# A change to a kernel

A Trainium2 kernel in Tile for eight cores. Each change is traced through the code before it is run; then its result is given, and at the end why.

## The inputs

From the reference program:

~~~python
D_MODEL = 1024
BATCH = 1
SEQ = 256
DEPTH = 2
HEAD_DIM = 64
N_ATTN_HEADS = D_MODEL // HEAD_DIM
N_DIFF_HEADS = N_ATTN_HEADS // 4
DIL_GROUPS = ((128, 1), (512, 4), (2048, 16))
HEADS_PER_DIL = (N_ATTN_HEADS - N_DIFF_HEADS) // len(DIL_GROUPS)
N_DIL_HEADS = HEADS_PER_DIL * len(DIL_GROUPS)
DIL_WIDTH = N_DIL_HEADS * HEAD_DIM
DIFF_QK_DIM = HEAD_DIM // 2
DIFF_QK_WIDTH = N_DIFF_HEADS * 2 * DIFF_QK_DIM
DIFF_V_WIDTH = N_DIFF_HEADS * HEAD_DIM
ATTN_IN_WIDTH = 3 * DIL_WIDTH + 2 * DIFF_QK_WIDTH + DIFF_V_WIDTH
ATTN_SPLITS = [DIL_WIDTH, 2 * DIL_WIDTH, 3 * DIL_WIDTH,
               3 * DIL_WIDTH + DIFF_QK_WIDTH, 3 * DIL_WIDTH + 2 * DIFF_QK_WIDTH]
BLOCK = 128
HGRN_HEADS = 8
HGRN_EXPAND = 128
HGRN_FORGET_DIM = HGRN_HEADS * HGRN_EXPAND
HGRN_VDIM = D_MODEL // HGRN_HEADS
HGRN_CHUNK = 64
HGRN_IN_WIDTH = 2 * HGRN_FORGET_DIM + 2 * D_MODEL
D_FF = 2816
N_EXPERTS = 8
TOP_K = 2
D_FF_EXPERT = 3584
N_EVEN = (DEPTH + 1) // 2
N_ODD = DEPTH // 2
def setup_float32(seed: int = 0) -> dict:
    key = jax.random.key(0)
    ks = iter(jax.random.split(key, 40))
    nrm = lambda shape, scale: jax.random.normal(next(ks), shape, F32) * scale
    gain = lambda shape: 1.0 + nrm(shape, 0.02)
    D, E, O = D_MODEL, N_EVEN, N_ODD
    return {
        "x": nrm((BATCH, SEQ, D), 1.0),
        "attn_norm": gain((E, D)),
        "attn_w_in": nrm((E, D, ATTN_IN_WIDTH), D ** -0.5),
        "dil_q_gain": gain((E, HEAD_DIM)),
        "dil_k_gain": gain((E, HEAD_DIM)),
        "diff_q_gain": gain((E, DIFF_QK_DIM)),
        "diff_k_gain": gain((E, DIFF_QK_DIM)),
        "diff_lambda_q1": nrm((E, DIFF_QK_DIM), 0.1),
        "diff_lambda_k1": nrm((E, DIFF_QK_DIM), 0.1),
        "diff_lambda_q2": nrm((E, DIFF_QK_DIM), 0.1),
        "diff_lambda_k2": nrm((E, DIFF_QK_DIM), 0.1),
        "diff_out_gain": gain((E, HEAD_DIM)),
        "attn_w_out": nrm((E, D, D), D ** -0.5),
        "ffn_norm": gain((E, D)),
        "ffn_w_gate": nrm((E, D, D_FF), D ** -0.5),
        "ffn_w_up": nrm((E, D, D_FF), D ** -0.5),
        "ffn_w_down": nrm((E, D_FF, D), D_FF ** -0.5),
        "hgrn_norm": gain((O, D)),
        "hgrn_w_in": nrm((O, D, HGRN_IN_WIDTH), D ** -0.5),
        "hgrn_lb_logits": nrm((DEPTH, HGRN_FORGET_DIM), 0.5),
        "hgrn_out_gain": gain((O, HGRN_VDIM)),
        "hgrn_w_out": nrm((O, D, D), D ** -0.5),
        "moe_norm": gain((O, D)),
        "moe_w_router": nrm((O, D, N_EXPERTS), D ** -0.5),
        "moe_w_gate": nrm((O, N_EXPERTS, D, D_FF_EXPERT), D ** -0.5),
        "moe_w_up": nrm((O, N_EXPERTS, D, D_FF_EXPERT), D ** -0.5),
        "moe_w_down": nrm((O, N_EXPERTS, D_FF_EXPERT, D), D_FF_EXPERT ** -0.5),
    }
def setup_float32(seed=0):
    import zlib
    import numpy as np
    out = dict(_drawn_inputs(seed))
    spreads = {}
    factors = {'dil_q_gain': 3.86,
     'dil_k_gain': 2.762,
     'diff_q_gain': 3.966,
     'diff_k_gain': 3.127,
     'diff_lambda_q1': 2.787,
     'diff_lambda_k1': 8.0,
     'diff_out_gain': 2.781,
     'hgrn_out_gain': 2.766,
     'ffn_norm': 3.067,
     'moe_norm': 3.418}
    for name, (base, spread) in spreads.items():
        noise = np.random.default_rng([zlib.crc32(name.encode()), seed]).standard_normal(out[name].shape)
        drawn = base * np.exp(spread * noise) if base else spread * noise
        out[name] = __import__('jax').numpy.asarray(drawn.astype(out[name].dtype))
    for name, factor in factors.items():
        out[name] = (out[name] * factor).astype(out[name].dtype)
    return out
def setup_inputs():
    return {k: jnp.asarray(v).astype(jnp.bfloat16) for k, v in setup_float32(0).items()}
~~~

## The kernel

This version passes the check below. Parts that the changes do not touch are left out, as marked.

~~~python
import contextlib
import math
import numpy as np
import ml_dtypes
import concourse.bass as bass
from concourse import mybir
from concourse.kernels.custom_comms.mesh import tile_mesh_allgather_device, tile_mesh_alltoall_device
F32 = mybir.dt.float32
F16 = mybir.dt.float16
BF = mybir.dt.bfloat16
I32 = mybir.dt.int32
U16 = mybir.dt.uint16
AF = mybir.ActivationFunctionType
ALU = mybir.AluOpType
AX = mybir.AxisListType
ALL = ("core_a", "core_b", "hbm")
RG = [list(range(8))]
EPS = 1e-6
LAM_INIT = 0.8 - 0.6 * math.exp(-0.3 * 0)
def input_shard_spec():
    return {
        "attn_w_out": (None, None, ALL),
# ... lines 23 to 35 left out
BIG = 1e30
def const_tables():
    slopes = 2.0 ** (-8.0 * (np.arange(16) + 1.0) / 16)
    par = np.zeros((8, 128, 16), np.float32)
    for r in range(8):
        h = r // 2
        for slot, hd in enumerate((h, 8 + h, 4 + h, 12 + h)):
            par[r, :, slot] = -slopes[hd]
        par[r, :, 4 + r] = 1.0
        par[r, :, 12] = 128.0 if r % 2 else 1e32
    c = np.arange(16)
    t = np.arange(256)
# ... lines 48 to 57 left out
    def __init__(self, base, size):
        self.o, self.end = base, base + size
    def __call__(self, nbytes):
        o = self.o
        self.o += (nbytes + 31) // 32 * 32
        assert self.o <= self.end, (self.o, self.end)
        return o
SZ = {F32: 4, F16: 2, BF: 2, I32: 4}
def kernel(tc, ins, outs):
# ... lines 67 to 73 left out
    TOTAL = P_SZ + X_SZ + E1_SZ + E2_SZ + GU_SZ
# ... lines 75 to 79 left out
    with tc.sbuf_pool(name="sb", bufs=1) as pool, nc.allow_low_precision("fp16 activations"), nc.allow_non_contiguous_dma("weights"), contextlib.ExitStack() as es, tc.manual_schedule(engines={mybir.EngineType.PE, mybir.EngineType.Activation, mybir.EngineType.DVE, mybir.EngineType.SP}):
        def T(b, name, shape, dt):
            n = SZ[dt]
            for s in shape[1:]:
                n *= s
            return pool.tile(shape, dt, name=name, offset=b(n))
# ... lines 86 to 155 left out
        def colload(t, c, ap, p0, n):
            g.dma_start(out=t[p0:p0 + n, c:c + 1], in_=ap.rearrange("o d -> d o"))
# ... lines 158 to 179 left out
        def wload(out_, in_, probe, units=4):
            todo.append((out_, in_, probe, units))
        def pump(upto=None, hold=None):
            while todo and (upto is None or issued[0] < upto):
                out_, in_, probe, units = todo.pop(0)
                nc.sync.dma_start(out=out_, in_=in_)
                probes.append((probe, units))
                issued[0] += 1
                while sum(u for _, u in probes) >= 16:
                    nc.sync.value_load(probes.pop(0)[0])
            if hold is not None:
                nc.sync.value_load(hold.bitcast(I32))
# ... lines 192 to 197 left out
        def kload(t, src, n):
            for h in range(4):
                wload(t[:, 2 * h:2 * h + 2, :], src.rearrange("(k p) f -> p k f", p=128)[:, 2 * h:2 * h + 2, :], t[0:1, 2 * h + 1, n - 2:n].bitcast(I32), 3 if n < 512 else 4)
        kload(wfg, ins["ffn_w_gate"][0], 352)
        kload(wfu, ins["ffn_w_up"][0], 352)
# ... lines 203 to 213 left out
        def load_gu(b):
            pair = []
            for j, src in enumerate((mg, mu)):
                t = pool.tile([128, 8, 512], BF, name=f"wgu{b}_{j}", offset=GU0 + (2 * b + j) * 8192)
                kload(t, src[:, b * 512:(b + 1) * 512], 512)
                pair.append(t)
            wgu.append(pair)
        wdn = []
        def load_dn(n):
            for i in range(len(wdn), len(wdn) + n):
                off = E20 + i * 2048 if i < 12 else E10 + (i - 12) * 2048 if i < 24 else GU0 + (i - 24) * 2048
                t = pool.tile([128, 4, 256], BF, name=f"wdn{i}", offset=off)
                f0, c0 = i % 7 * 512, i // 7 * 256
                wload(t[:], md[f0:f0 + 512, c0:c0 + 256].rearrange("(k p) d -> p k d", p=128), t[0:1, 3, 254:256].bitcast(I32))
                wdn.append(t)
        for b in range(4):
            load_gu(b)
# ... lines 231 to 240 left out
        wps = psW.tile([128, 256], F32, name="wps")
        def warm(n):
            for _ in range(n):
                nc.tensor.matmul(wps[:], lhsT=wz[:, 0:128], rhs=wz[:], start=True, stop=True)
        def table(func):
            s.activation(tdum[0:1, 1:2], tdum[0:1, 0:1], func)
# ... lines 247 to 250 left out
        with tc.psum_pool(name="psA", bufs=1, reuse_waits="tile") as ps:
# ... lines 252 to 266 left out
            for i in range(2):
                pt = ps.tile([128, 8, 128], BF, name=f"ptx{i}", tag=f"b{i}")
# ... lines 269 to 281 left out
            for i in range(2):
                s.activation(junk[:, 0:1024], xt[i][:], AF.Square, accum_out=ssx[:, bass.ds((ahalf if i == 0 else 1 - ahalf), 1)])
            bias = T(bA, "bias", [128, 4, 256], F32)
            ebt = T(bA, "ebt", [128, 2], F32)
            rsx = T(bA, "rsx", [128, 2], F32)
            s.activation(rsx[:], ssx[:], AF.Sqrt, scale=1.0 / 1024, bias=epsc[:])
            pq = ps.tile([128, 256], F32, name="pq", tag="b2")
            pk = [ps.tile([128, n], F32, name=f"pk{i}", tag=("b3", "b0", "b1")[i]) for i, n in enumerate((256, 128, 128))]
            pv = [ps.tile([128, 256], F32, name=f"pv{t}", tag=("b4", "b2")[t]) for t in range(2)]
            def proj(o, t, s0, s1, c0, first, last):
                for z, hx in enumerate((hi, lo)):
                    for k in range(8):
                        nc.tensor.matmul(o[:, c0:c0 + (s1 - s0) * 64], lhsT=hx[:, k, t * 128:(t + 1) * 128], rhs=wqkv[:, k, s0:s1, :], start=first and k + z == 0, stop=last and k + z == 8)
                        if s0 == 0 and z == 0:
                            warm(1)
            nst = [T(bA, f"nst{i}", [128, 5], F32) for i in range(3)]
            sqs = [T(bA, f"sqs{i}", [128, 256], F32) for i in range(2)]
            xn = [T(bA, f"xn{i}", [128, 256], F32) for i in range(3)]
            def norm(i, src, h0, h1, mid=lambda: None):
                c0, c1 = h0 * 64, (h1 * 64 if h1 < 5 else 256)
                sq = sqs[i % 2]
                n = nst[i]
# ... lines 304 to 327 left out
            def gains():
                v.tensor_copy(gqb[0:64, 1:2], gqb[0:64, 0:1])
                v.tensor_copy(gkb[0:64, 1:2], gkb[0:64, 0:1])
                v.tensor_scalar(gcol[:], gqb[:], 0.125, None, ALU.mult)
                v.tensor_copy(gk32[:], gkb[:])
                v.tensor_scalar(gcol[64:128, 1:2], gqb[64:128, 1:2], 32.0 ** -0.5, None, ALU.mult)
                v.tensor_tensor(gcol[:], gcol[:], gk32[:], ALU.mult)
            def mkbias(i):
                v.tensor_scalar(bias[:, i, :], dist[:], par[:, i:i + 1], None, ALU.mult)
# ... lines 337 to 339 left out
            pqT = ps.tile([128, 2, 128], F32, name="pqT", tag="b5")
# ... lines 341 to 352 left out
            def vproj(n):
                for t, z, k in vlist[:n]:
                    nc.tensor.matmul(pv[t][:], lhsT=(hi, lo)[z][:, k, t * 128:(t + 1) * 128], rhs=wqkv[:, k, 8:12, :], start=k + z == 0, stop=k + z == 8)
                del vlist[:n]
# ... lines 357 to 359 left out
            pkT = ps.tile([128, 2, 256], F32, name="pkT", tag="b6")
            def vscale(t):
                v.tensor_scalar(vs[:, t, :], pv[t][:], rsx[:, t:t + 1], None, ALU.mult)
# ... lines 363 to 369 left out
            sA = ps.tile([128, 512], F32, name="sA", tag="b0")
            sB = ps.tile([128, 256], F32, name="sB", tag="b3")
            sD = [ps.tile([128, 256], F32, name=f"sD{i}", tag=("b5", "b1")[i]) for i in range(2)]
# ... lines 373 to 395 left out
            Z = T(bA, "Z", [128, 3], F32)
# ... lines 397 to 416 left out
            pp4 = [ps.tile([128, 2, 128], F32, name=f"ppt{b}", tag=("b5", "b1", "b6", "b0")[b]) for b in range(4)]
            PT = T(Bump(hi_off, 4096), "PT", [128, 8, 128], F16)
            pm = [ps.tile([128, 128], F32, name=f"pm{f}", tag=("b3", "b4")[f]) for f in range(2)]
            pm2 = [None]
            pd = ps.tile([128, 128], F32, name="pd", tag="b2")
# ... lines 422 to 424 left out
            def pvm(b):
                f, g2 = b // 2, b % 2
                if b == 2:
                    pm2[0] = ps.tile([128, 128], F32, name="pm2", tag="b0")
                for t in range(2):
                    nc.tensor.matmul((pm2[0] if b == 2 else pm[f])[g2 * 64:(g2 + 1) * 64, :], lhsT=vs[:, t, b * 64:(b + 1) * 64], rhs=PT[:, 2 * b + t, :], start=t == 0, stop=t == 1)
            def ptm(b):
                for t in range(2):
                    o = (0, 512, 256)[b] + t * 128
                    nc.tensor.matmul(pp4[b][:, t, :], lhsT=Pm[:, o:o + 128], rhs=dg[:], start=True, stop=True)
# ... lines 435 to 458 left out
        def send_h(ph_, gc, h, hall, ss_in, upto):
# ... lines 460 to 462 left out
            pr = psS.tile([128, 2], F32, name="pssr", tag="prs")
# ... lines 464 to 472 left out
        def rstd_token(ss_in):
            v.tensor_reduce(rtok[:], ss_in[:].rearrange("p r t -> p t r"), AX.X, ALU.add)
            s.activation(rtok[:], rtok[:], AF.Sqrt, bias=epsc[:], scale=1.0 / 1024)
            v.reciprocal(rtok[:], rtok[:])
        def bcast_mm(ps_tile, col_, scr):
            v.tensor_copy(scr[:], col_[:].unsqueeze(2).to_broadcast([128, 2, 128]))
            for t in range(2):
                nc.tensor.matmul(ps_tile[:, t * 128:(t + 1) * 128], lhsT=scr[:, t, :], rhs=id32, start=True, stop=True)
# ... lines 481 to 493 left out
        if True:
            with tc.psum_pool(name="psO", bufs=1, reuse_waits="tile") as ps:
                po = ps.tile([128, 256], F32, name="po")
# ... lines 497 to 505 left out
            with tc.psum_pool(name="psF", bufs=1, reuse_waits="tile") as ps:
                FT = [(0, 128), (128, 128), (256, 96)]
# ... lines 508 to 514 left out
                prs = psS.tile([128, 256], F32, name="prs", tag="prs")
                pgt = []
                for i, (f0, fn) in enumerate(FT):
                    pg = [ps.tile([128, 256], F32, name=f"pg{i}{j}", tag=f"g{2 * (i % 2) + j}") for j in range(2)]
                    for j, w in enumerate((wfg, wfu)):
                        for k in range(8):
                            nc.tensor.matmul(pg[j][0:fn, :], lhsT=w[:, k, f0:f0 + fn], rhs=hallB[:, k, :], start=k == 0, stop=k == 7)
                        if i == 0 and j == 0:
                            bcast_mm(prs, rtok, rex)
                            s.activation(rstd[:], prs[:], AF.Copy)
                    t = gu[i % 2]
                    v.tensor_tensor(t[0][0:fn, :], pg[0][0:fn, :], rstd[0:fn, :], ALU.mult)
                    s.activation(sil[i % 2][0:fn, :], t[0][0:fn, :], AF.Silu)
                    v.tensor_tensor(t[1][0:fn, :], pg[1][0:fn, :], rstd[0:fn, :], ALU.mult)
                    v.tensor_tensor(hid[0:fn, i, :], sil[i % 2][0:fn, :], t[1][0:fn, :], ALU.mult)
                snd = T(bE2, "snd", [128, 8, 256], F16)
                pd2 = [ps.tile([128, 2, 256], F32, name=f"pd2{i}", tag=f"g{i}") for i in (2, 3, 0, 1)]
                def fdown(b, i0, i1):
                    for i in range(i0, i1):
                        for j in range(2):
                            f0, fn = FT[i]
                            d = 2 * b + j
                            nc.tensor.matmul(pd2[b][:, j, :], lhsT=wfd[0:fn, i, d * 128:(d + 1) * 128], rhs=hid[0:fn, i, :], start=i == 0 and j == 0, stop=i == 2 and j == 1)
                fdown(0, 0, 2)
                fdown(1, 0, 2)
# ... lines 540 to 551 left out
                pr2 = ps.tile([128, 256], F32, name="pr2", tag="g0")
# ... lines 553 to 557 left out
            with tc.psum_pool(name="psH", bufs=1, reuse_waits="tile") as ps:
# ... lines 559 to 568 left out
                pg2 = ps.tile([128, 128], F32, name="pg2", tag="t3")
# ... lines 570 to 576 left out
                prs = psS.tile([128, 256], F32, name="prs2", tag="prs")
                pp = {a: ps.tile([128, 256], F32, name=f"pp{a}", tag=f"pp{a}") for a in (1, 0, 3)}
# ... lines 579 to 581 left out
                def proj(a):
                    for k in range(8):
                        nc.tensor.matmul(pp[a][:], lhsT=whi[:, k, a, :], rhs=hallB[:, k, :], start=k == 0, stop=k == 7)
# ... lines 585 to 592 left out
                pvh = ps.tile([128, 2, 128], F32, name="pvh", tag="t1")
# ... lines 594 to 601 left out
                G = T(bH, "G", [128, 4, 2, 32], F32)
                R = T(bH, "R", [128, 4, 2, 32], F32)
# ... lines 604 to 618 left out
                def bc(t, b):
                    return t[:, :, b, 31:32].to_broadcast([128, 4, 32])
                KT = T(bH, "KT", [128, 4, 2, 32], F32)
                QT = T(bH, "QT", [128, 4, 2, 32], F32)
                QE = T(bH, "QE", [128, 4, 2, 32], F16)
                QV = T(bH, "QV", [128, 3, 64], F16)
                KS = T(bH, "KS", [128, 4, 2, 32], F16)
# ... lines 626 to 638 left out
                v.tensor_tensor(KT[:], k4, R[:], ALU.mult)
                v.tensor_tensor(KT[:, :, 0, :], KT[:, :, 0, :], bc(G, 0), ALU.mult)
                v.tensor_tensor(QT[:, :, 0, :], QT[:, :, 0, :], bc(R, 0), ALU.mult)
                v.tensor_tensor(KS[:].rearrange("p a b c -> p a (b c)"), KTf, G[:, :, 1, 31:32].to_broadcast([128, 4, 64]), ALU.mult)
                v.tensor_tensor(nrm[3][:], pp[3][:], rstd[:], ALU.mult)
                psc2 = ps.tile([128, 2, 64], F32, name="psc2", tag="t2")
                pks = ps.tile([128, 2, 128], F16, name="pks", tag="t3")
                for c in range(4):
                    nc.tensor.matmul(psc2[(c % 2) * 64:(c % 2) * 64 + 64, c // 2, :], lhsT=KTf[:, c, :], rhs=QTf[:, c, :], start=True, stop=True)
                for t in range(2):
                    nc.tensor.transpose(pks[:, t, :], KS[:].rearrange("p a b c -> p (a b c)")[:, t * 128:(t + 1) * 128], id16[:])
                kst = T(bH, "kst", [128, 2, 128], F16)
                s.activation(kst[:], pks[:], AF.Copy)
                s.activation(sig[3][:], nrm[3][:], AF.Sigmoid)
                table(AF.Sqrt)
                v.copy_predicated(PTm[:], cmask.rearrange("p (a b) -> p a b", a=2).bitcast(U16), psc2[:])
                S16 = T(bH, "S16", [128, 3, 128], F16)
                pka = ps.tile([128, 2, 128], F32, name="pka", tag="t1")
                pkb = ps.tile([128, 128], F32, name="pkb", tag="pp1")
                kvt = {0: pka[:, 0, :], 2: pka[:, 1, :], 1: pkb[:]}
                for c in (0, 2, 1):
                    r0 = (c % 2) * 64
                    nc.tensor.matmul(kvt[c], lhsT=kst[r0:r0 + 64, c // 2, :], rhs=vh[r0:r0 + 64, c // 2, :], start=True, stop=True)
                v.tensor_copy(S16[:, 2, :], pkb[:])
                v.tensor_copy(S16[:, 0:2, :], pka[:])
                po2 = [ps.tile([128, 2, 64], F32, name=f"po{i}", tag=("pp0", "t2")[i]) for i in range(2)]
                so = T(bH, "so", [128, 256], BF)
                so4 = so[:].rearrange("p (a b c) -> p a b c", a=2, b=2)
                for c in (0, 2, 1, 3):
                    r0 = (c % 2) * 64
                    nc.tensor.matmul(po2[c % 2][:, c // 2, :], lhsT=vh[r0:r0 + 64, c // 2, :], rhs=PTm[r0:r0 + 64, c // 2, :], start=c < 2, stop=False)
                for c, kv, qe in ((1, 0, QEf[:, 1, :]), (2, 1, QEf[:, 2, :]), (2, 0, QV[:, 0, :]), (3, 2, QEf[:, 3, :]), (3, 1, QV[:, 1, :]), (3, 0, QV[:, 2, :])):
                    nc.tensor.matmul(po2[c % 2][:, c // 2, :], lhsT=S16[:, (0, 2, 1)[kv], :], rhs=qe, start=False, stop=kv == 0 and c >= 2)
                s.activation(so4[:, :, 0, :], po2[0][:], AF.Square)
                s.activation(so4[:, :, 1, :], po2[1][:], AF.Square)
                warm(3)
                pso = ps.tile([128, 2], F32, name="pso", tag="t1")
                for t in range(2):
                    nc.tensor.matmul(pso[:, t:t + 1], lhsT=so[:, t * 128:(t + 1) * 128], rhs=onesb[:, 0:1], start=True, stop=True)
                warm(4)
                ro = T(bH, "ro", [128, 2], F32)
                s.activation(ro[:], pso[:], AF.Sqrt, bias=epsc[:], scale=1.0 / 128)
                sg = T(bH, "sg", [128, 256], F32)
                sg4, sig4 = (x_[:].rearrange("p (a b c) -> p a b c", a=2, b=2) for x_ in (sg, sig[3]))
                v.reciprocal(ro[:], ro[:])
                prb = ps.tile([128, 256], F32, name="prb", tag="pp1")
                bcast_mm(prb, ro, rex)
                for i in range(2):
                    v.scalar_tensor_tensor(sg4[:, :, i, :], sig4[:, :, i, :], col[:, 3:4], po2[i][:], ALU.mult, ALU.mult)
                os_ = T(bP, "os", [128, 256], F16)
                v.tensor_tensor(os_[:], sg[:], prb[:], ALU.mult)
                pump(64, os_[0:1, 0:2])
                tile_mesh_allgather_device(tc, hallA[:], os_[:], "R p f -> S p R f", replica_groups=RG, stream="a")
                load_dn(12)
                ph = ps.tile([128, 256], F32, name="ph", tag="t1")
                phT = [ps.tile([128, 128], F32, name=f"phT{t}", tag=("t2", "t3")[t]) for t in range(2)]
                pl = ps.tile([128, 2, 8], F32, name="pl", tag="pp0")
                hgT = hgs[:].rearrange("p (t d) -> p t d", t=2)
                plw = T(bP, "plw", [128, 18], F32)
                for t in range(2):
                    nc.tensor.matmul(phT[t][:], lhsT=hown[1][:, t * 128:(t + 1) * 128], rhs=id32, start=True, stop=False)
                nc.tensor.matmul(ph[:], lhsT=id32, rhs=hown[1][:], start=True, stop=False)
                def h2T(t):
                    for r in range(8):
                        nc.tensor.matmul(phT[t][:], lhsT=hallA[:, r, t * 128:(t + 1) * 128], rhs=who[:, r, :], start=False, stop=r == 7)
                warm(10)
                for r in range(8):
                    nc.tensor.matmul(ph[:], lhsT=who[:, r, :], rhs=hallA[:, r, :], start=False, stop=r == 7)
                v.tensor_scalar(hg32[:], ph[:], col[:, 2:3], None, ALU.mult)
                h2T(0)
                h2T(1)
                for t in range(2):
                    nc.tensor.matmul(pl[:, t, :], lhsT=hg32[:, t * 128:(t + 1) * 128], rhs=idw[:, 128:136], start=True, stop=True)
                v.tensor_tensor(hgT[:, 0, :], phT[0][:], g2row[:], ALU.mult)
                s.activation(rex[:, 0, :], phT[0][:], AF.Square, accum_out=plw[:, 16:17])
                v.tensor_tensor(hgT[:, 1, :], phT[1][:], g2row[:], ALU.mult)
                v.tensor_copy(plw[:, 0:16].rearrange("p (t e) -> p t e", t=2), pl[:])
                s.activation(rex[:, 1, :], phT[1][:], AF.Square, accum_out=plw[:, 17:18])
                for t in range(2):
                    s.activation(h3t[:, t, :], phT[t][:], AF.Copy)
            bM = Bump(X0, X_SZ)
            hidm = T(bM, "hidm", [128, 28, 256], BF)
            xe = [T(bM, f"xe{k}", [128, 2, 256], BF) for k in range(4)]
            sel_off = bM.o
            sel = T(bM, "sel", [128, 2, 256], BF)
            selg = T(bM, "selg", [128, 2, 256], BF)
            sg2 = T(bM, "sg2", [128, 2, 256], BF)
            hallT = hallB[:].rearrange("p (t r) d2 -> p t r d2", t=2).rearrange("p t r (q d) -> p t (r q) d", q=2)
            sst_.close()
            ps = sst_.enter_context(tc.psum_pool(name="psM", bufs=1, reuse_waits="tile"))
            pgs = [ps.tile([128, 2, 256], F32, name=f"pgm{i}") for i in range(4)]
            if True:
                pump(69, plw[0:1, 17:18])
                with tc.collective(replica_groups=RG, shared_outs=[hallT, L9[:]], sems=2, stream="b") as cc:
                    i0 = cc.remote_dma_broadcast_einops(L9[:], plw[:], remote_sem=cc.sems[0], repeat="R p f -> S p R f")
                    i1 = cc.remote_dma_broadcast_einops(hallT, hgT, remote_sem=cc.sems[1], repeat="R p t d -> S p t R d")
                    cc.wait_inc(cc.sems[0], i0, acquire=[L9[:]])
                    cc.wait_inc(cc.sems[1], i1, acquire=[hallT])
                pxr = [ps.tile([128, 2, 256], F32, name=f"pxr{i}", tag=f"r{i}") for i in range(2)]
                for p_ in pgs + pxr:
                    for j in range(2):
                        nc.tensor.matmul(p_[:, j, :], lhsT=wz[:, 0:128], rhs=wz[:], start=True, stop=True)
                lg = mm[:, 0:16].rearrange("p (t e) -> p t e", t=2)
                v.tensor_reduce(mm[:, 0:18], L9[:].rearrange("p r f -> p f r"), AX.X, ALU.add)
                s.activation(rtok[:], mm[:, 16:18], AF.Sqrt, bias=epsc[:], scale=1.0 / 1024)
                table(AF.Silu)
                pump()
                L = mm[:, 20:36].rearrange("p (a b) -> p a b", a=2)
                M8 = mm[:, 36:52].rearrange("p (a b) -> p a b", a=2)
                t16 = mm[:, 52:68].rearrange("p (a b) -> p a b", a=2)
                own, gate, rt, rtr = mm[:, 68:70], mm[:, 70:72], mm[:, 72:74], mm[:, 74:76]
                pos = mm[:, 76:79]
                v.tensor_tensor(t16, lg, par[:, 4:12].unsqueeze(1).to_broadcast([128, 2, 8]), ALU.mult)
                v.max(M8[:, 0, :], lg[:, 0, 0:8])
                v.tensor_reduce(own, t16, AX.X, ALU.add)
                v.max(M8[:, 1, :], lg[:, 1, 0:8])
                rtb = T(bP, "rtb", [128, 2], BF)
                v.tensor_tensor(rtb[:], own, M8[:, :, 1], ALU.is_ge)
                v.tensor_tensor(rt, own, M8[:, :, 1], ALU.is_ge)
                ppos = ps.tile([128, 4], F32, name="ppos", tag="tr")
                nc.tensor.matmul(ppos[:, 0:1], lhsT=triU, rhs=rtb[:, 0:1], start=True, stop=True)
                nc.tensor.matmul(ppos[:, 1:2], lhsT=onesb[:], rhs=rtb[:, 0:1], start=True, stop=False)
                nc.tensor.matmul(ppos[:, 1:2], lhsT=triU, rhs=rtb[:, 1:2], start=False, stop=True)
                nc.tensor.matmul(ppos[:, 2:3], lhsT=onesb[:], rhs=rtb[:, 0:1], start=True, stop=False)
                nc.tensor.matmul(ppos[:, 2:3], lhsT=onesb[:], rhs=rtb[:, 1:2], start=False, stop=True)
                v.reciprocal(rtok[:], rtok[:])
                v.tensor_tensor(rtr, rt, rtok[:], ALU.mult)
                v.tensor_scalar(cnti[:, 0:1], ppos[0:1, 2:3], 1.0, 256.0, ALU.max, ALU.min)
                v.tensor_copy(pos, ppos[:, 0:3])
                warm(8)
                one = nc.tensor.to_reg(1)
                for t in range(2):
                    v.tensor_scalar(sel[:, t, :], ctab[:, 128:384], pos[:, t:t + 1], rtr[:, t:t + 1], ALU.is_equal, ALU.mult)
                ve, vn = {}, {}
                for e in (v, s):
                    vn[e] = e.value_load(cnti[0:1, 0:1], min_val=1, max_val=256)
                    ve[e] = [e.shape_register(i) for i in range(2)]
                    e.move_shape(ve[e], [[(256, 2), (1, vn[e])], [(1, vn[e])]])
                nreg = nc.tensor.value_load(cnti[0:1, 0:1], min_val=1, max_val=256)
                sr, sr2 = [nc.tensor.shape_register(i) for i in range(2)]
                nc.tensor.move_shape([sr], [[(one, nreg), (one, one), (one, one), (one, one)]])
                for k2 in range(4):
                    pxe = pxr[k2] if k2 < 2 else pgs[k2]
                    for j in range(2):
                        k = 2 * k2 + j
                        for t in range(2):
                            nc.tensor.matmul(pxe[:, j, :].shape_from_register(sr), lhsT=hallT[:, t, k, :], rhs=sel[:, t, :].shape_from_register(sr), start=t == 0, stop=t == 1)
                    if k2 % 2 == 0:
                        v.tensor_copy(xe[k2][:].shape_from_register(ve[v][0]), pxe[:].shape_from_register(ve[v][0]))
                    else:
                        s.activation(xe[k2][:].shape_from_register(ve[s][0]), pxe[:].shape_from_register(ve[s][0]), AF.Copy)
                nc.tensor.move_shape([sr2], [[(one, ((nreg + 127) >> 8) * 127 + 1), (one, one), (one, one), (one, one)]])
                vw = {}
                for e in (v, s):
                    vw[e] = e.shape_register(2)
                    e.move_shape([vw[e]], [[(1, ((vn[e] + 127) >> 8) * 127 + 129)]])
                warm(3)
                v.tensor_tensor(mm[:, 80:82], M8[:, :, 0], M8[:, :, 1], ALU.add)
                v.scalar_tensor_tensor(mm[:, 82:84], own, 2.0, mm[:, 80:82], ALU.mult, ALU.subtract)
                v.tensor_tensor(mm[:, 82:84], mm[:, 82:84], rtok[:], ALU.mult)
                s.activation(gate, mm[:, 82:84], AF.Tanh, scale=0.5)
                v.tensor_scalar(gate, gate, 0.5, 0.5, ALU.mult, ALU.add)
                v.tensor_tensor(gate, gate, rt, ALU.mult)
                for t in range(2):
                    v.tensor_scalar(selg[:, t, :], ctab[:, 128:384], pos[:, t:t + 1], gate[:, t:t + 1], ALU.is_equal, ALU.mult)
        if True:
            NB = 4
            silm = [T(bP, f"silm{i}", [128, 256], BF) for i in range(2)]
            for t_ in silm:
                g.memset(t_[:], 0.0)
            for f in range(28):
                pg = pgs[f % NB]
                b, fo = f // 4, (f % 4) * 128
                order = [(j, k) for j in range(2) for k in range(8)] if f else [(j, 2 * k2 + i) for k2 in range(4) for j in range(2) for i in range(2)]
                for m, (j, k) in enumerate(order):
                    nc.tensor.matmul(pg[:, j, :].shape_from_register(sr), lhsT=wgu[b][j][:, k, fo:fo + 128], rhs=xe[k // 2][:, k % 2, :].shape_from_register(sr), start=m == 0 or (f > 0 and k == 0), stop=m == 15 or (f > 0 and k == 7))
                s.activation(silm[f % 2][:].shape_from_register(ve[s][1]), pg[:, 0, :].shape_from_register(ve[s][1]), AF.Silu)
                v.tensor_tensor(hidm[:, f, :], silm[f % 2][:], pg[:, 1, :], ALU.mult)
                if f == 3:
                    load_dn(4)
                    pump()
                    nc.tensor.matmul(wps[:, 0:8], lhsT=id16[:], rhs=hallA[:, 0, 0:8], start=True, stop=True)
                if f == 4:
                    for i in range(2):
                        v.tensor_scalar(idp[:, i, :], idb, par[:, 10 + i:11 + i], None, ALU.mult)
            pst = ps.tile([128, 2, 256], BF, name="pst", tag="tr")
            for t in range(2):
                for st in range(2):
                    nc.tensor.transpose(pst[:, st, t * 128:(t + 1) * 128], selg[:, t, st * 128:(st + 1) * 128], idb)
            v.tensor_copy(sg2[:], pst[:])
            PARTS = ((0, 1, 2, 3), (4, 5), (6, 7))
            bS = Bump(X0 + 14336, 4096)
            sndm = [T(bS, f"sndm{i}", [128, 8, 2, 16 * len(d_)], F16) for i, d_ in enumerate(PARTS)]
            bY = Bump(sel_off, 2048)
            yT = [T(bY, f"yT{i}", [128, 256], BF) for i in range(2)]
            ys = [T(bY, f"ys{i}", [128, 2, 128], BF) for i in range(2)]
            bR, bF = Bump(hallA_off, 4096), Bump(hallB_off, 4096)
            rcv = [T(bR, f"rcv{i}", [128, 8, 32 * len(d_)], F16) for i, d_ in enumerate(PARTS)]
            fin = [T(bF, f"fin{i}", [128, 2, 8, 16 * len(d_)], BF) for i, d_ in enumerate(PARTS)]
            fo_ = [T(bP, f"fo{i}", [128, 2, 16 * len(d_)], BF) for i, d_ in enumerate(PARTS)]
            for i in range(2):
                g.memset(yT[i][:], 0.0)
                g.memset(ys[i][:], 0.0)
            def down(d, f0=0, f1=28):
                py = pgs[d % 2][:, 0, :]
                for f in range(f0, f1):
                    nc.tensor.matmul(py.shape_from_register(sr), lhsT=wdn[d // 2 * 7 + f // 4][:, f % 4, d % 2 * 128:d % 2 * 128 + 128], rhs=hidm[:, f, :].shape_from_register(sr), start=f == 0, stop=f == 27)
                if f1 == 28:
                    if d == 7:
                        s.activation(yT[1][:].shape_from_register(ve[s][1]), py.shape_from_register(ve[s][1]), AF.Copy)
                    else:
                        v.tensor_copy(yT[d % 2][:].shape_from_register(ve[v][1]), py.shape_from_register(ve[v][1]))
            ptrs = [ps.tile([128, 2, 128], F32, name=f"ptr{i}", tag=("tr", "r1")[i]) for i in range(2)]
            for p_ in ptrs:
                nc.tensor.matmul(p_[:, 1, :], lhsT=wz[:, 0:128], rhs=wz[:, 0:128], start=True, stop=True)
            def wide(ap, st):
                return ap.shape_from_register(sr2) if st else ap
            def slotmajor(d):
                ptr = ptrs[d % 2]
                for st in range(2):
                    nc.tensor.matmul(wide(ptr[:, st, :], st), lhsT=yT[d % 2][:, st * 128:(st + 1) * 128], rhs=wide(idb, st), start=True, stop=True)
                o_, i_ = [a[:].rearrange("p s j -> p (s j)").shape_from_register(vw[v if d == 7 else s]) for a in (ys[d % 2], ptr)]
                if d == 7:
                    v.tensor_copy(o_, i_)
                else:
                    s.activation(o_, i_, AF.Copy)
            def residual(d):
                for t in range(2):
                    nc.tensor.matmul(pgs[2 + d % 2][:, 0, t * 128:(t + 1) * 128], lhsT=idp[:, d - 6, :], rhs=h3t[:, t, :], start=t == 0, stop=False)
            def scatter(d):
                psc3 = pgs[2 + d % 2]
                i = 0 if d < 4 else d // 2 - 1
                ns = 8 // len(PARTS[i])
                s0 = (d - PARTS[i][0]) * ns
                o = sndm[i][:, s0:s0 + ns, :, :]
                P_ = [psc3[:, 0, t * 128:(t + 1) * 128] for t in range(2)]
                for t in range(2):
                    for st in range(2):
                        nc.tensor.matmul(wide(P_[t], st), lhsT=sg2[:, st, t * 128:(t + 1) * 128], rhs=wide(ys[d % 2][:, st, :], st), start=d < 6 and st == 0, stop=(d < 6 or t == 1) and st == 1)
                if d < 6:
                    for t in range(2):
                        v.scalar_tensor_tensor(o[:, :, t, :], h3t[:, t, :].rearrange("p (s j) -> p s j", s=ns), par[:, 4 + d:5 + d], P_[t].rearrange("p (s j) -> p s j", s=ns), ALU.mult, ALU.add)
                else:
                    o_, i_ = o.rearrange("p s t j -> p t s j"), psc3[:, 0, :].rearrange("p (t s j) -> p t s j", t=2, s=ns)
                    if d == 6:
                        v.tensor_copy(o_, i_)
                    else:
                        s.activation(o_, i_, AF.Copy)
            def send(i):
                tile_mesh_alltoall_device(tc, rcv[i][:], sndm[i][:].rearrange("p s t j -> p s (t j)"), replica_groups=RG, stream=f"x{i}")
            def finish(i):
                n = 32 * len(PARTS[i])
                pr3 = ps.tile([128, 128], F32, name="pr3", tag="r0")
                for r in range(8):
                    nc.tensor.matmul(pr3[:, 0:n], lhsT=id16[:], rhs=rcv[i][:, r, :], start=r == 0, stop=r == 7)
                v.tensor_copy(fo_[i][:].rearrange("p t j -> p (t j)"), pr3[:, 0:n])
                tile_mesh_allgather_device(tc, fin[i][:], fo_[i][:], "R p t j -> S p t R j", replica_groups=RG, stream=f"y{i}")
                c0, c1 = PARTS[i][0] * 128, (PARTS[i][-1] + 1) * 128
                nc.sync.dma_start(out=out[0].rearrange("(t p) d -> p t d", p=128)[:, :, c0:c1], in_=fin[i][:].rearrange("p t r j -> p t (r j)"))
            for d in range(6):
                down(d)
                if d >= 1:
                    slotmajor(d - 1)
                if 2 <= d < 5:
                    scatter(d - 2)
            down(6, 0, 16)
            scatter(3)
            send(0)
            slotmajor(5)
            scatter(4)
            down(7, 0, 16)
            scatter(5)
            send(1)
            down(6, 16, 24)
            down(7, 16, 20)
            down(6, 24, 28)
            down(7, 20, 28)
            residual(6)
            slotmajor(6)
            residual(7)
            slotmajor(7)
            scatter(6)
            scatter(7)
            send(2)
            for i in range(3):
                finish(i)
            sst_.close()
~~~

## The check

Each version is built for the chip and then run in the instruction-level simulator with its race detector on. The run must end, and the outputs must be finite and agree with the reference within bounds. A version can fail by a data race, a semaphore race, a deadlock, NaN or inf, wrong values, a read of memory that it has not written, or a refusal by the build. The simulator fills memory that was never written with NaN and refuses most reads of bytes that still belong to an earlier tile. Tile gives a tile its slot at its first write; tiles of one tag take their slots in the order in which the code first writes them, while other ready work may be reordered; a deadlock over slots is found when the kernel is built.

## Change 1, to the kernel above

~~~diff
--- before.py
+++ after.py
@@ -836,9 +836,10 @@
             rcv = [T(bR, f"rcv{i}", [128, 8, 32 * len(d_)], F16) for i, d_ in enumerate(PARTS)]
             fin = [T(bF, f"fin{i}", [128, 2, 8, 16 * len(d_)], BF) for i, d_ in enumerate(PARTS)]
             fo_ = [T(bP, f"fo{i}", [128, 2, 16 * len(d_)], BF) for i, d_ in enumerate(PARTS)]
-            for i in range(2):
-                g.memset(yT[i][:], 0.0)
-                g.memset(ys[i][:], 0.0)
+            ys.append(silm[0][:].rearrange("p (s j) -> p s j", s=2))
+            yi = [0, 1, 0, 2, 0, 1, 0, 1]
+            for t_ in (*yT, *ys[0:2]):
+                g.memset(t_[:], 0.0)
             def down(d, f0=0, f1=28):
                 py = pgs[d % 2][:, 0, :]
                 for f in range(f0, f1):
@@ -857,7 +858,7 @@
                 ptr = ptrs[d % 2]
                 for st in range(2):
                     nc.tensor.matmul(wide(ptr[:, st, :], st), lhsT=yT[d % 2][:, st * 128:(st + 1) * 128], rhs=wide(idb, st), start=True, stop=True)
-                o_, i_ = [a[:].rearrange("p s j -> p (s j)").shape_from_register(vw[v if d == 7 else s]) for a in (ys[d % 2], ptr)]
+                o_, i_ = [a[:].rearrange("p s j -> p (s j)").shape_from_register(vw[v if d == 7 else s]) for a in (ys[yi[d]], ptr)]
                 if d == 7:
                     v.tensor_copy(o_, i_)
                 else:
@@ -874,7 +875,7 @@
                 P_ = [psc3[:, 0, t * 128:(t + 1) * 128] for t in range(2)]
                 for t in range(2):
                     for st in range(2):
-                        nc.tensor.matmul(wide(P_[t], st), lhsT=sg2[:, st, t * 128:(t + 1) * 128], rhs=wide(ys[d % 2][:, st, :], st), start=d < 6 and st == 0, stop=(d < 6 or t == 1) and st == 1)
+                        nc.tensor.matmul(wide(P_[t], st), lhsT=sg2[:, st, t * 128:(t + 1) * 128], rhs=wide(ys[yi[d]][:, st, :], st), start=d < 6 and st == 0, stop=(d < 6 or t == 1) and st == 1)
                 if d < 6:
                     for t in range(2):
                         v.scalar_tensor_tensor(o[:, :, t, :], h3t[:, t, :].rearrange("p (s j) -> p s j", s=ns), par[:, 4 + d:5 + d], P_[t].rearrange("p (s j) -> p s j", s=ns), ALU.mult, ALU.add)
@@ -895,24 +896,16 @@
                 tile_mesh_allgather_device(tc, fin[i][:], fo_[i][:], "R p t j -> S p t R j", replica_groups=RG, stream=f"y{i}")
                 c0, c1 = PARTS[i][0] * 128, (PARTS[i][-1] + 1) * 128
                 nc.sync.dma_start(out=out[0].rearrange("(t p) d -> p t d", p=128)[:, :, c0:c1], in_=fin[i][:].rearrange("p t r j -> p t (r j)"))
-            for d in range(6):
-                down(d)
-                if d >= 1:
-                    slotmajor(d - 1)
-                if 2 <= d < 5:
-                    scatter(d - 2)
-            down(6, 0, 16)
-            scatter(3)
-            send(0)
-            slotmajor(5)
-            scatter(4)
-            down(7, 0, 16)
-            scatter(5)
-            send(1)
-            down(6, 16, 24)
-            down(7, 16, 20)
-            down(6, 24, 28)
-            down(7, 20, 28)
+            after = {(2, 0): [(slotmajor, 0)], (2, 1): [(slotmajor, 1), (scatter, 0)], (2, 2): [(scatter, 1)],
+                     (4, 0): [(slotmajor, 2)], (4, 1): [(slotmajor, 3), (scatter, 2)],
+                     (6, 0): [(slotmajor, 4)], (6, 1): [(slotmajor, 5), (scatter, 4)],
+                     (6, 3): [(scatter, 3), (send, 0)], (6, 4): [(scatter, 5), (send, 1)]}
+            for d in (0, 2, 4, 6):
+                for c in range(7):
+                    down(d, 4 * c, 4 * c + 4)
+                    down(d + 1, 4 * c, 4 * c + 4)
+                    for fn, i in after.get((d, c), ()):
+                        fn(i)
             residual(6)
             slotmajor(6)
             residual(7)
~~~

### Trace

1. The diff, hunk by hunk.
 - Setup: `ys` gains a third entry, a view of `silm[0]` as [128, 2, 128]. `yi = [0, 1, 0, 2, 0, 1, 0, 1]` is new. The gpsimd memsets now cover `yT[0..1]` and `ys[0..1]` in another order.
 - `slotmajor`: its destination becomes `ys[yi[d]]`.
 - `scatter`: its moving operand becomes `ys[yi[d]][:, st, :]`.
 - Schedule: the `down` calls become pairs (d, d+1) in seven chunks of four f. `slotmajor`, `scatter` and `send` are hung on the `after` dictionary. PSUM touched: `pgs[0..3]` and `ptrs` (tags "tr", "r1"). No tag or shape is new.

2. Legality and space of the new operand. `silm` is `T(bP, ..., [128, 256], BF)`, 512 bytes per partition. The view splits 256 into 2 x 128, which is `ys`'s shape and dtype. `a[:]` on it is a slice of an access pattern, and the rearrange merges steps 128 and 1 back into one run of 256, so the one-dimension `vw` register fits as it does on `ys[0]`. ACT writes SBUF and PE reads SBUF. Nothing is allocated, and the slice `ys[0:2]` keeps the view out of the memset.

3. Does `silm[0]` hold bytes that spoil d=3? It was zeroed by `g.memset(t_[:], 0.0)` and then overwritten on even f by the Silu, last at f=26, so its content is stale rather than unwritten. The extent of `slotmajor`'s write decides.
 - `vw` is `((vn + 127) >> 8) * 127 + 129`. For vn=1 to 128 the shift gives 0, so 129 columns; for vn=129 to 256 it gives 1, so 256 columns.
 - `scatter` reads st=0 in full, columns 0 to 127. For st=1 it reads through `sr2`, `((nreg + 127) >> 8) * 127 + 1`: 1 column (128), or 128 columns (128 to 255).
 - Written 129 against read 0..128, and written 256 against read 0..255: the extents match in both cases, so no stale Silu value is read.
 - The source `ptr` is covered too: st=0 gets 128 columns and st=1 gets 1 or 128 by the same `sr2`.

4. Does the zero tail of `yT` survive? `down` writes only vn columns of `yT`. The rest comes from `g.memset` over `yT`, still present, and vn never changes between pairs. The lhsT `yT[:, 128:256]` is therefore initialised and finite. The memsets overwrite `sel`/`selg` memory (`bY = Bump(sel_off, 2048)`); the `selg` transposes precede them in the code, and Tile makes the first writes of `yT` and `ys` wait until the tiles written earlier on their bytes have had their last use.

5. Does anything still use `silm[0]` when d=3 writes it? The last reader is the f=26 `v.tensor_tensor(hidm[:, f, :], silm[f % 2][:], ...)`. The ACT write of `slotmajor(3)` is to the same tile through a view, so Tile makes it wait for that DVE read. `hidm[:, 26, :]` must also exist before `down(0, 24, 28)` reads it, far earlier than chunk (4, 1). Nothing printed writes `silm[0]` afterwards; `fo_` follows it in `bP` at a higher offset.

6. Lifetimes of `ys`, in the new order.
 - (2,0): slotmajor(0) to ys[0]. (2,1): slotmajor(1) to ys[1], scatter(0) reads ys[0]. (2,2): scatter(1) reads ys[1].
 - (4,0): slotmajor(2) to ys[0]. (4,1): slotmajor(3) to ys[2], scatter(2) reads ys[0].
 - (6,0): slotmajor(4) to ys[0]. (6,1): slotmajor(5) to ys[1], scatter(4) reads ys[0]. (6,3): scatter(3) reads ys[2]. (6,4): scatter(5) reads ys[1].
 - Tail: slotmajor(6) to ys[0], slotmajor(7) to ys[1], then scatters 6 and 7.
 With `d % 2`, slotmajor(5) would have replaced d=3's data before its late scatter; `yi[3] = 2` prevents that. Every scatter reads its own d.

7. Lifetimes of `yT`. `yT[0]` is written at the end of chunk 6 of pair 0 and read by slotmajor(0) at (2,0), before d=2 writes it at (2,6). d=2 is read at (4,0) before d=4 writes at (4,6); d=4 at (6,0) before d=6 at (6,6). The odd side is the same one chunk later: (2,1), (4,1), (6,1). For d=7 the writer is ACT, and slotmajor(7) reads after it. All eight d reach `f1 == 28` at c=6, since 4*6+4 = 28.

8. Can interleaved accumulation lose partial sums? The Trainium skill's PSUM page says a first matmul clears the written-bits of its whole 2 KiB bank on the quadrants it writes. `pgs[0]` and `pgs[1]` are [128, 2, 256] F32, 2048 bytes, one bank each. `start=f == 0` fires once per d, only in that d's own bank. Between chunks, PE writes go to `ptrs` or `pgs[2]`/`pgs[3]`, which are other tiles in other banks. The order of f inside each group stays 0..27, so the sums are unchanged.

9. The scatter banks. Even d uses `pgs[2]`, odd d `pgs[3]`. Scatter(3) and scatter(5) share `pgs[3]`: the second's first matmul must wait for the two `scalar_tensor_tensor` reads of the first, a dependency inside one tile. In one bank, t=1's start clears t=0's bits only after t=0's two matmuls are done. For d=6 and 7 `residual` starts with t=0 and the later matmuls use start=False: t=1 finds clear bits and overwrites, then the scatters add. Scatter(4) and scatter(5) are read out before `residual` by the same tile tracking.

10. Could in-order queues cycle? At (2,0) PE issues the new pair's chunk, which waits for DVE to copy `pgs[0]` and `pgs[1]`; those copies wait for earlier matmuls and for the memsets of `yT`, also earlier in the code. slotmajor(0) then needs DVE's `yT[0]`, already queued. ACT's copy follows its matmuls, and scatter(0) follows after (2,1). At (6,4) scatter(5) needs DVE reads queued at (6,3). Every wait points to earlier code, so no cycle appears. Tags "tr", "r1" and "r0" keep their first-write order: `ptrs` are written by the warm matmuls before the loop, `pr3` only in `finish`.

11. The sends. send(0) needs d=0..3, complete after scatter(3) at (6,3); send(1) needs 4 and 5, complete at (6,4). Both follow in code order, and send(2) is unchanged. `sndm` lies over `xe`, whose last readers are the f=27 gate/up matmuls, ahead of any scatter. Streams x0, x1, x2 are issued in the old order.

12. Weights and names. `wdn[d // 2 * 7 + f // 4]` is used as 0..6, 7..13, 14..20, 21..27, tile c for both members of a pair, with loads complete by `pump()` at f==3 in issue terms and tracked per tile. The loop rebinds `fn`, `i` and `c`; `fdown`, which sets its own `fn`, has already run, `send` and `finish` take `i` as a parameter, and `scatter` sets its own `i`.

13. Weighing. No fault was found. The riskiest new access is scatter(3)'s read of `ys[2]`, the stale Silu buffer. It is closed by `vw`'s 129 or 256 columns covering `sr2`'s 1 or 128, and by `yi[3] = 2` keeping it until (6,3). The remaining doubt is how the builder takes the sliced view with a shape register. The forecast is that the version passes.

Verdict before the run: it passes the check (chance of passing: 88 in 100).

### Result

The version passed the check.

## Why change 1 passed

A near version deadlocked:

~~~text
concourse.bass_interp.DeadlockException: Deadlock detected!
Tile sndm0_2135 (needed by I-2244, InstTensorScalarPtr from kernel.py::881) is waiting for a slot of tag 'offset=40416 bytes=2048 bufs=1 align_bytes=32' of pool 'sb' (bufs=1); live tiles on the bytes of that tag's free slots: xe0_1309.
If tiles on the same bytes must be live at the same time, give one of them other bytes, for example with offset= or a larger ring window.
Core 0, ins I-2245, InstTensorScalarPtr from kernel.py::881 deadlocked waiting for instruction I-2244, InstTensorScalarPtr from kernel.py::881 to start in instruction I-2245
[cut]
~~~

From that version to this one:

~~~diff
--- before.py
+++ after.py
@@ -837,7 +837,7 @@
             fin = [T(bF, f"fin{i}", [128, 2, 8, 16 * len(d_)], BF) for i, d_ in enumerate(PARTS)]
             fo_ = [T(bP, f"fo{i}", [128, 2, 16 * len(d_)], BF) for i, d_ in enumerate(PARTS)]
-            ys.append(xe[0][:, 0, :].rearrange("p (s j) -> p s j", s=2))
+            ys.append(silm[0][:].rearrange("p (s j) -> p s j", s=2))
             yi = [0, 1, 0, 2, 0, 1, 0, 1]
-            for t_ in (*yT, *ys):
+            for t_ in (*yT, *ys[0:2]):
                 g.memset(t_[:], 0.0)
             def down(d, f0=0, f1=28):
~~~

The fragile place is the bytes under the third `ys` entry. `bS = Bump(X0 + 14336, 4096)` starts right after `hidm` (28 × 256 × 2 = 14336 bytes), so `sndm[0]`, 2048 bytes, lies on `xe[0]` and `xe[1]`, 1024 each. `sndm[0]` gets its slot at its first write, in `scatter(0)` at (2, 1).

The near version viewed `xe[0]`. `slotmajor(3)` at (4, 1) and `scatter(3)` at (6, 3) then still used that tile, so it could not be released. The message names this: `sndm0_2135` waits for the slot and `xe0_1309` is live. I-2244 and I-2245 are likely the two `scalar_tensor_tensor` writes of `scatter(0)`. DVE stalls there, so its later copies into `yT` never run, and `slotmajor(3)` cannot run either.

Here `ys.append(silm[0][:]...)` takes bytes from `bP`, where no printed later tile lies, while `xe[0]` ends with the f=27 gate/up matmuls. Skipping the view's memset is safe: `vw` writes 129 or 256 columns, and `sr2` makes the scatter read 128 + 1 or 128 + 128.

The rule, from the message and the stated slot behaviour: a tile's first write waits until every earlier tile on its bytes is finished with. The near version gave no program for a chip; this one was not run on a chip.

The trace in hindsight. The forecast was right. Steps 5 and 11 decided it together: step 5 found no printed writer of `silm[0]` after d=3 and `fo_` at a higher offset, and step 11 placed `sndm` over `xe` with its last readers at f=27. Those are the facts that separate this version from the deadlocked one, though the trace did not join them into a slot check on the view. Step 3's extents recount correctly.



Step 12's "loads complete by `pump()`" rests partly on left-out lines: the printed `load_dn(12)` and `load_dn(4)` give 16 of the 28 `wdn` tiles. The result settles step 13's doubt about the sliced view with a shape register.

To carry over. When a finished tile is reused as scratch under a new view, list the tiles placed on its bytes and check that the view's last use precedes their first write, on every engine queue involved.
